# A change to a kernel

A Trainium2 kernel in raw Bass. Each change is traced through the code before it is run; then its result is given, and at the end why.

## The inputs

From the reference program:

~~~python
D_MODEL = 1024
BATCH = 1
SEQ = 1024
DEPTH = 1
CHUNK = 64
Q_BLOCK = 128
HEAD_DIM = 64
N_HEADS_FOX = 8
N_HEADS_DSA = 8
IDX_HEADS = 8
IDX_DIM = 64
TOPK_MAX = 256
ROPE_THETA = 10000.0
N_GROUPS = 4
EXPERTS_PER_GROUP = 8
N_EXPERTS = N_GROUPS * EXPERTS_PER_GROUP
TOP_K_INNER = 2
D_EXPERT = 512
EPS = 1e-6
W_FOX = N_HEADS_FOX * HEAD_DIM
W_DSA = N_HEADS_DSA * HEAD_DIM
IN_SPLITS = (W_FOX, W_FOX, W_FOX, N_HEADS_FOX,
             W_DSA, HEAD_DIM, HEAD_DIM,
             IDX_HEADS * IDX_DIM, IDX_DIM, IDX_HEADS,
             D_MODEL, D_MODEL)
IN_COLS = 3 * W_FOX + N_HEADS_FOX + W_DSA + 2 * HEAD_DIM + IDX_HEADS * IDX_DIM + IDX_DIM + IDX_HEADS + 2 * D_MODEL
N_ATTN_HEADS = 8
N_DELTA_HEADS = 8
ATTN_WIDTH = N_ATTN_HEADS * HEAD_DIM
DELTA_WIDTH = N_DELTA_HEADS * HEAD_DIM
MIX_WIDTH = ATTN_WIDTH + DELTA_WIDTH
DILATED_BRANCHES = ((128, 1), (512, 4), (2048, 16))
PAD_UNIT = 2048
N_BUCKETS = 32
MAX_DISTANCE = 2048
CONV_WIDTH = 4
NEG_INF = -1e30
def setup_inputs(seed=0):
    out = dict(first_inputs(seed))
    for name, value in second_inputs(seed + 1).items():
        if name != "x":
            out[name + "_2"] = value
    return out
def setup_inputs(seed=0):
    import zlib
    import numpy as np
    out = dict(_drawn_inputs(seed))
    spreads = {}
    factors = {'ada_b': 2.975,
     'norm1_g': 5.06,
     'norm2_g': 2.759,
     'b_gate': 8.0,
     'qn_fox': 8.0,
     'kn_fox': 8.0,
     'qn_dsa': 8.0,
     'kn_dsa': 8.0,
     'router_b_grp': 8.0,
     'router_b_exp': 8.0,
     'norm_attn_g_2': 4.325,
     'rel_bias_2': 3.257,
     'delta_norm_g_2': 8.0,
     'norm_ffn_g_2': 3.701}
    for name, (base, spread) in spreads.items():
        noise = np.random.default_rng([zlib.crc32(name.encode()), seed]).standard_normal(out[name].shape)
        drawn = base * np.exp(spread * noise) if base else spread * noise
        out[name] = __import__('jax').numpy.asarray(drawn.astype(out[name].dtype))
    for name, factor in factors.items():
        out[name] = (out[name] * factor).astype(out[name].dtype)
    return out
~~~

## The kernel

This version passes the check below. Parts that the changes do not touch are left out, as marked.

~~~python
from contextlib import ExitStack, contextmanager
import numpy as np
import concourse.bass as bass
from concourse import mybir
P = 128
S = 1024
D = 1024
NT = S // P
KD = D // P
H = 8
DH = 64
W = H * DH
# ... lines 13 to 35 left out
AX = mybir.AxisListType.X
# ... lines 37 to 53 left out
def stage(nc, g):
# ... lines 55 to 57 left out
    while numbers:
        run = sum(1 for n, number in enumerate(numbers) if number == numbers[0] + n)
# ... lines 60 to 77 left out
        last = nc.tensor.matmul(out[:, j:j + 1], row[:, j * P:(j + 1) * P], pick[:, :], start=True, stop=True)
# ... lines 79 to 90 left out
def modulation(nc, g, x_dram, space, aT, o):
    NJ = 6 * D // P
    with stage(nc, g) as ctx:
# ... lines 94 to 96 left out
        row = [aT[:, 2 + b, 0:CH] for b in range(2)]
# ... lines 98 to 116 left out
        for n, v in enumerate([g.d["c"][0], g.d["c_2"][0], g.d["norm1_g"][0], g.d["norm2_g"][0],
# ... lines 118 to 239 left out
def sparse_columns(nc, g, x_dram, o, hT, dqT, dkT, iqT, ikT, dv, wi, scratch, space, aT):
    G = H + 1
    HF = DH // 2
    REST = 3 * DH + 2 * H
    with stage(nc, g) as ctx:
        sb = lambda n, shape, dt=F32: ctx.enter_context(nc.sbuf_tensor("sc_" + n, shape, dt))
        bank = [ctx.enter_context(nc.psum_tensor(f"sc_bank{b}", [P, CH], F32)) for b in range(8)]
# ... lines 247 to 249 left out
        X, Y = ([scratch[:, n * 2 * G * DH:(n + 1) * 2 * G * DH].rearrange("p (s h d) -> p s h d", s=2, d=DH) for n in (b, b + 1)] for b in (0, 2))
# ... lines 251 to 278 left out
        def _(pe):
# ... lines 280 to 293 left out
            def flip_y(t):
                pe.wait_ge(ready, t + 1)
                for n, (s, to) in enumerate(turns):
# ... lines 297 to 300 left out
                    if to is None:
                        for j in range(2):
                            for half in (slice(0, DH), slice(DH, P)):
                                last = nc.tensor.matmul(ps[half, j, :], Y[t % 2][:, j, H, :], g.ident[:, :], start=True, stop=True)
                    else:
                        for j in range(H // 2):
                            last = nc.tensor.transpose(ps[:, j, :], Y[t % 2][:, s, 2 * j:2 * j + 2, :].rearrange("p h d -> p (h d)"), g.ident[:, :])
# ... lines 308 to 320 left out
        def _(act):
# ... lines 322 to 336 left out
            def copy_y(t):
                cols = slice(t * P, (t + 1) * P)
                for n, (s, to) in enumerate(turns):
# ... lines 340 to 348 left out
            for t in range(NT):
# ... lines 350 to 352 left out
                nc.scalar.copy(X[t % 2][:, 0, H, :], bank[4][:, 0:DH])
                nc.scalar.copy(dv[:, t, :], bank[4][:, DH:2 * DH])
                nc.scalar.copy(X[t % 2][:, 1, H, :], bank[4][:, 2 * DH:3 * DH])
                nc.scalar.copy(wi[:, t, :], bank[4][:, 3 * DH:REST]).then_inc(rest_copied, 1)
                act.wait_ge(dq_done, t + 1)
                nc.scalar.copy(X[t % 2][:, 0, 0:H, :], bank[2][:, :].rearrange("p (h d) -> p h d", d=DH)).then_inc(dq_copied, 1)
# ... lines 359 to 365 left out
                nc.scalar.copy(X[t % 2][:, 1, 0:H, :], bank[3][:, :].rearrange("p (h d) -> p h d", d=DH)).then_inc(iq_copied, 1)
# ... lines 367 to 370 left out
        def _(dve):
# ... lines 372 to 379 left out
            def rotate(t, s):
                a, b = X[t % 2][:, s, :, 0:HF], X[t % 2][:, s, :, HF:DH]
                to = Y[t % 2][:, s, :, :]
# ... lines 383 to 390 left out
            for t in range(NT):
                mine = X[t % 2][:, 0, :, :]
# ... lines 393 to 418 left out
    columns = [C_FQ, C_FK, C_FV] + list(range(C_GATE, N1, CH))
# ... lines 420 to 443 left out
def choose(nc, g, iqT, ikT, mask, hT, wi, space, aT):
    HALF = [slice(0, DH), slice(DH, P)]
    with stage(nc, g) as ctx:
# ... lines 447 to 455 left out
        row = [sb(f"row{b}", [P, CH]) for b in range(2)]
        one = sb("one", [P, 1])
# ... lines 458 to 467 left out
        columns, vectors, tasks, shares, left = side_work()
# ... lines 469 to 472 left out
        gates = [i for i, (n, t) in enumerate(tasks) if columns[n] >= C_GATE]
# ... lines 474 to 476 left out
        def _(sp):
            sp.dma_start(gate_bias[:, :], row_bcast(g.d["b_gate"][0], 2 * D)).then_inc(bias_loaded, 16)
            for i, (n, t) in enumerate(tasks):
# ... lines 480 to 490 left out
        def _(pe):
# ... lines 492 to 511 left out
            for u, (t, p) in enumerate(pairs):
# ... lines 513 to 515 left out
                for c in range(0, w_, CH):
                    n = min(CH, w_ - c)
                    for a in range(2):
                        last = nc.tensor.matmul(s_ps[a][:, c // CH, 0:n], iqT[HALF[a], p, t * P:(t + 1) * P], ikT[HALF[a], c:c + n], start=True, stop=True)
# ... lines 520 to 523 left out
        def _(act):
# ... lines 525 to 533 left out
            for u, (t, p) in enumerate(pairs):
# ... lines 535 to 616 left out
def attending(nc, g, dqT, dkT, dv, wi, mask, space, dsa, aT):
    PAIRS = H // 2
    HALF = [slice(0, DH), slice(DH, P)]
    with stage(nc, g) as ctx:
        sb = lambda n, shape, dt=F32: ctx.enter_context(nc.sbuf_tensor("ad_" + n, shape, dt))
        qk = space[:, 0:NT * 2 * W].rearrange("p (t n) -> p t n", n=2 * W)
        qkT = qk.rearrange("p t (s h n) -> p t s h n", s=2, n=P)
        by_head = lambda a: a.rearrange("p (h d) -> p h d", d=DH)
# ... lines 625 to 630 left out
        lf, tmp, before = (space[:, 13 * D + 3 * P + n * NT * H:13 * D + 3 * P + (n + 1) * NT * H].rearrange("p (t h) -> p t h", h=H) for n in range(3))
        F = space[:, 14 * D - NT * H:14 * D].rearrange("p (h t) -> p h t", t=NT)
# ... lines 633 to 663 left out
        groups, sums, lines, turn_group, share_group, n = [], None, None, {}, [], 0
        for u, (fox, t, ps) in enumerate(units):
# ... lines 666 to 688 left out
        smalls += [(gcol[half, s:s + 1], g.d[name][0].rearrange("(d u) -> d u", u=1)) for s, name in enumerate(("qn_fox", "kn_fox")) for half in HALF]
        block = ctx.enter_context(nc.Block())
        @block.sync
        def _(sp):
# ... lines 693 to 698 left out
            sp.dma_start(qk, rows(g.d["proj1"])[:, :, C_FQ:C_FQ + 2 * W]).then_inc(qk_loaded, 16)
# ... lines 700 to 722 left out
        def _(pool):
            pool.wait_ge(qk_loaded, 16)
            for t in range(NT):
                if t >= 2:
                    pool.wait_ge(q_reduced, t - 1)
                nc.gpsimd.tensor_tensor(square[t % 2], qk[:, t, :], qk[:, t, :], ALU.mult).then_inc(squared, 1)
            pool.wait_ge(q_inverted, 1)
            for t in range(NT):
                nc.gpsimd.tensor_tensor(by_head(qk[:, t, :]), by_head(qk[:, t, :]), q_stat[:, t, :].unsqueeze(2).broadcast_to([P, 2 * H, DH]), ALU.mult).then_inc(normed, 1)
# ... lines 732 to 743 left out
        def _(pe):
# ... lines 745 to 747 left out
            def scores(u):
# ... lines 749 to 755 left out
                for i, p in enumerate(ps):
                    for c in range(0, w, CH):
                        n = min(CH, w - c)
                        for a in range(2):
                            q = qkT[HALF[a], t, 0, p, :] if fox else dqT[HALF[a], p, t * P:(t + 1) * P]
                            k = qkT[HALF[a], c // P:(c + n) // P, 1, p, :] if fox else dkT[HALF[a], c:c + n]
# ... lines 762 to 765 left out
            def flips(u, n, first, blocks):
                pe.wait_ge(exped, 2 * pairs_before[u] + blocks[-1][0] + 1)
                room(n)
                for b, (i, j) in enumerate(blocks):
# ... lines 770 to 778 left out
            def values(u):
# ... lines 780 to 787 left out
                for n, p in enumerate(ps):
                    for j in range(t + 1):
                        for a in range(2):
                            h = 2 * p + a
                            to = v[:, j, h * DH:(h + 1) * DH] if fox else dv[:, j, :]
                            last = nc.tensor.matmul(o_ps[T % 2][HALF[a], p, :], to, eT[u % 2][:, (2 * n + a) * (t + 1) + j, :], start=j == 0, stop=j == t)
# ... lines 794 to 813 left out
            for u in range(U):
                if u + 1 < U:
                    scores(u + 1)
                for i, group in enumerate(groups[u]):
# ... lines 818 to 883 left out
        def _(dve):
# ... lines 885 to 916 left out
            for u in range(U):
# ... lines 918 to 947 left out
                if U_REDUCE <= u < U_REDUCE + NT:
                    t = u - U_REDUCE
                    dve.wait_ge(squared, t + 1)
                    nc.vector.tensor_reduce(q_stat[:, t, :], by_head(square[t % 2]), AX, ALU.add).then_inc(q_reduced, 1)
# ... lines 952 to 983 left out
NG, EG, NE, F = 4, 8, 32, 512
# ... lines 985 to 991 left out
HALF = P // 2
# ... lines 993 to 997 left out
def joining(nc, g, space, dsa, aT):
# ... lines 999 to 1001 left out
    with stage(nc, g) as ctx:
        sb = lambda n, shape, dt=F32: ctx.enter_context(nc.sbuf_tensor("jn_" + n, shape, dt))
        duo = [ctx.enter_context(nc.psum_tensor(f"jn_duo{b}", [P, 2, CH], F32)) for b in range(4)]
        bank = [duo[b // 2][:, b % 2, :] for b in range(8)]
# ... lines 1006 to 1021 left out
        both = sb("both", [P, NT, 2, NE])
# ... lines 1023 to 1034 left out
        CHUNKS, Q = 6 * D // CH, 32
        acc, acc_turned = sb("acc", [P, CH]), sb("acc_turned", [P, CH])
        parts, same_row = sb("parts", [P, CHUNKS, CH // Q]), sb("same_row", [P, Q])
# ... lines 1038 to 1121 left out
        def _(pe):
# ... lines 1123 to 1221 left out
            for q in range(P // Q):
                some = parts[:, :, :].rearrange("p n (j q) -> p (n j) q", q=P // Q)[:, :, q]
                last = nc.tensor.matmul(bank[4][q * Q:(q + 1) * Q, 0:CHUNKS * CH // P], same_row[:, :], some, start=True, stop=True)
            last.then_inc(summed, 1)
            bias_lines(1)
            for n, columns in enumerate((range(2 * EARLY), range(2 * EARLY, 2 * NT))):
# ... lines 1228 to 1342 left out
        def _(dve):
# ... lines 1344 to 1349 left out
            V.tensor_reduce(same_row[:, :], g.ident[:, :].rearrange("p (a i) -> p i a", i=Q), AX, ALU.add).then_inc(rows_same, 1)
# ... lines 1351 to 1376 left out
            def weigh(at, t, ks=range(KD)):
                if (at, t) in chunk_at:
# ... lines 1379 to 1393 left out
                    V.tensor_reduce(parts[:, n, :], acc_turned[:, :].rearrange("p (b i) -> p b i", i=Q), AX, ALU.add).then_inc(folded, 1)
# ... lines 1395 to 1446 left out
            chain(V.memset(ahead[:, 0, NE // 2:NE], HALF / P))
# ... lines 1448 to 1490 left out
            chain(TS(taken_off[:, :], size_rank[:, :], NE // 4 - 0.5, float(HALF), ALU.is_lt, ALU.mult))
# ... lines 1492 to 1549 left out
def experts(nc, g, ctx, space, dsa, aT, duo, affine, affine_loaded, merged, tiles):
# ... lines 1551 to 1559 left out
    act_s, act_t = (dsa[:, 7 * D + n * F:7 * D + (n + 1) * F] for n in range(2))
# ... lines 1561 to 1589 left out
        last = turns_but(sp, 1)
        more = turns_but(sp, 2)
# ... lines 1592 to 1653 left out
        turn(last, final=True)
# ... lines 1655 to 1668 left out
        def gather(at, n, b, where=2):
# ... lines 1670 to 1691 left out
    def tensor(pe):
        last_turn = turns_but(pe, 1)
        pe.sem_inc(y_done, 1)
        def up(places, ps, done):
            wide = P // len(places)
            for k in range(KD):
                for n, place in enumerate(places):
# ... lines 1699 to 1709 left out
        def down(places):
            wide = P // len(places)
            for c in range(0, D, CH):
                for k in range(F // P):
                    for n, place in enumerate(places):
# ... lines 1715 to 1763 left out
        for n, (r, h) in enumerate(lines):
# ... lines 1765 to 1767 left out
    def scalar(act):
# ... lines 1769 to 1777 left out
        with act.Fori(0, turns) as i:
            for b in range(3):
                act.wait_ge(a_done, i * 3 + (b + 1))
                act.wait_ge(acted, i * 3 + b)
                nc.scalar.activation(act_s[:, :], a_ps[:, :], ACT.Silu).then_inc(silu, 1)
# ... lines 1783 to 1794 left out
    def vector(dve):
# ... lines 1796 to 1804 left out
        def activate(n):
            dve.wait_ge(silu, n + 1)
            dve.wait_ge(b_done, n + 1)
            nc.vector.tensor_tensor(act_t[:, :], act_s[:, :], b_ps[:, :], ALU.mult).then_inc(acted, 1)
# ... lines 1809 to 1842 left out
    def did(self, instruction):
        instruction.then_inc(self.sem, 1)
    def wait(self, eng, name, t):
        if t >= 0:
            eng.wait_ge(self.sem, len(self.names) * t + self.names.index(name) + 1)
LEVELS = 5
# ... lines 1849 to 1852 left out
D_START, D_PACE = 53.0, 70.0
LOCAL_AT, LOCAL_STEP = 36.0, 2.25
# ... lines 1855 to 1864 left out
def mixer(nc, g, space):
# ... lines 1866 to 1868 left out
    with stage(nc, g) as ctx:
        sb = lambda n, shape: ctx.enter_context(nc.sbuf_tensor("mx_" + n, shape, F32))
        duo = [ctx.enter_context(nc.psum_tensor(f"mx_duo{b}", [P, 2, CH], F32)) for b in range(4)]
        bank = [duo[b // 2][:, b % 2, :] for b in range(8)]
        by_head = lambda b: b[:, :].rearrange("p (h d) -> p h d", d=DH)
# ... lines 1874 to 1901 left out
        qg, vb, kb, dw, diag, dec = (as_heads(early, n) for n in range(2, 8))
        decT, T_, vnew, o = (as_heads(late, n) for n in range(4))
        M, MT = [as_heads(late, 4 + b) for b in range(2)], [as_heads(late, 6 + b) for b in range(2)]
        qgT, wT = [sb(f"qgT{b}", pairs) for b in range(2)], [sb(f"wT{b}", pairs) for b in range(2)]
        kd, u, qk = ([sb(f"{n}{b}", heads) for b in range(2)] for n in ("kd", "u", "qk"))
        z, ssq = sb("z", heads), sb("ssq", heads)
        state = sb("state", [P, H // 2, DH])
# ... lines 1909 to 1934 left out
        pe_l = Steps(sem("pe_l"), ["kT", "qT", "qgT", "decay", "kk", "qk", "MT"] + [n for l in range(LEVELS) for n in (f"M{l}", f"MT{l}", f"up{l}")
                                  if n not in ("up0", f"MT{LEVELS - 1}")] + [f"up{LEVELS}", "u", "w", "wT"])
        act_l = Steps(sem("act_l"), ["kT", "qgT", "exp", "MT"] + rounds + ["u"])
        dve_l = Steps(sem("dve_l"), ["rhs", "diag", "qT", "sub", "M", "qk", "T"] + [n for l in range(LEVELS) for n in (f"MT{l}", f"up{l}")
                                    if n not in ("up0", f"MT{LEVELS - 1}")] + [f"up{LEVELS}", "w", "wT"])
        pool_l = Steps(sem("pool_l"), ["qg", "kd", "decT"])
        pe_s = Steps(sem("pe_s"), [n + j for j in "01" for n in ("wS", "qS", "kv", "qkv")])
        dve_s = Steps(sem("dve_s"), ["vnew0", "state0", "vnew1", "state1", "squares", "y"])
        act_s = Steps(sem("act_s"), ["o", "root"])
# ... lines 1944 to 1950 left out
        HALF = [slice(0, DH), slice(DH, P)]
# ... lines 1952 to 1958 left out
        at = B_START
# ... lines 1960 to 1971 left out
        kept = [n for n, j in enumerate(jobs) if j[1] in ("qkv", "z", "v")]
        piece = {"qkv": KD, "z": KD // 2, "v": KD // 2, "q": KD // 4, "k": KD // 4}
        place_of = {j[1:]: kept.index(n) for n, j in enumerate(jobs) if n in kept}
        done_by = lambda kind, columns=range(4): max(n for n, j in enumerate(jobs) if j[1] == kind and j[3] in columns) + 1
# ... lines 1976 to 1987 left out
        for unit, (t, ps) in enumerate(order):
# ... lines 1989 to 2003 left out
        local_at = lambda t, n: D_START + D_PACE * t + LOCAL_AT + LOCAL_STEP * n
# ... lines 2005 to 2009 left out
        for a in HALF:
# ... lines 2011 to 2014 left out
        def _(sp):
# ... lines 2016 to 2023 left out
            def halves():
                cols = [C_Z, C_Z + 256, C_VA, C_VA + 256, C_QA, C_QA + 256, C_KA, C_KA + 256]
                for n, c in enumerate(cols):
# ... lines 2027 to 2033 left out
                    else:
                        need = max(i for i, j in enumerate(jobs) if j[1] == "q" and j[3] // 2 == n % 2) + 1
# ... lines 2036 to 2038 left out
            def stores():
                for n, i in enumerate(kept):
# ... lines 2041 to 2105 left out
        def _(pe):
            mm = lambda out, a, b, start=True, stop=True: nc.tensor.matmul(out, a, b, start=start, stop=stop)
            C, X, Y, Z, S_, Q = (by_head(bank[b]) for b in range(2, 8))
# ... lines 2109 to 2121 left out
            def project():
                for n, (at, kind, t, c) in enumerate(jobs):
# ... lines 2124 to 2152 left out
            def table_sums():
# ... lines 2154 to 2158 left out
                for n, sel in enumerate((last_sel[:, 0, :], last_sel[:, 1, :], own[:, :])):
                    last = nc.tensor.matmul(bank[4][:, NT * H * n:NT * H * (n + 1)], sel, flat(tab[:, 0, :, :]), start=True, stop=True)
                last.then_inc(lasts, 1)
            def local():
                for t in range(NT):
                    k_, q_ = (qkv[:, a:a + W] for a in (W, 0))
                    yield local_at(t, 0)
# ... lines 2166 to 2171 left out
                    pe_l.did(last)
# ... lines 2173 to 2175 left out
                    pe_l.did(last)
                    yield local_at(t, 1)
                    pool_l.wait(pe, "qg", t)
                    dve_l.wait(pe, "wT", t - 1)
                    for n in range(4):
                        last = nc.tensor.transpose(Zp[:, n, :], qg[:, 2 * n:2 * n + 2, :].rearrange("p h d -> p (h d)"), g.ident[:, :])
                    pe_l.did(last)
                    yield local_at(t, 2)
                    dve_l.wait(pe, "diag", t)
                    act_l.wait(pe, "kT", t)
                    pe_l.did(mm(flat(X), square_ones[:, :], flat(diag[:, :, :])))
                    yield local_at(t, 3)
                    dve_l.wait(pe, "qT", t)
                    act_l.wait(pe, "qgT", t)
                    for par in range(2):
                        other = 1 - par
                        for hh in range(4):
                            for a in HALF:
                                kk = mm(Y[a, 2 * hh + par, :], dkT[HALF[par], hh, a], dkT[HALF[par], hh, a])
                                kq = mm(Z[a, 2 * hh + other, :], dkT[HALF[other], hh, a], dqT[HALF[other], hh, a])
                        if par == 0:
                            kk.then_inc(kk_even, 1)
                            kq.then_inc(kk_even, 1)
                            pe.wait_ge(kk_even, 2 * (t + 1))
                    pe_l.did(kk)
                    pe_l.did(kq)
                    yield local_at(t, 7)
                    dve_l.wait(pe, "M", t)
                    for h in range(H):
                        for a in HALF:
                            last = mm(X[a, h, :], M[0][a, h, :], g.ident[a, a])
                    pe_l.did(last)
                    for l in range(LEVELS):
                        a_, b_ = M[l % 2], MT[l % 2]
                        yield local_at(t, 9 + 3 * l)
                        if l == 0:
                            act_l.wait(pe, "MT", t)
                        else:
                            act_l.wait(pe, f"M{l - 1}", t)
                            dve_l.wait(pe, f"MT{l - 1}", t)
                        if l == 0:
                            for h in range(H):
                                for a in HALF:
                                    last = mm(X[a, h, :], b_[a, h, :], a_[a, h, :])
                            pe_l.did(last)
                            yield local_at(t, 10)
                            for h in range(H):
                                for a in HALF:
                                    last = mm(Y[a, h, :], a_[a, h, :], b_[a, h, :])
                            pe_l.did(last)
                        elif l < LEVELS - 1:
                            for phase in range(2):
                                for n in range(4):
                                    for r in range(2):
                                        h, to = n + 4 * phase, r ^ phase
                                        xx = mm(X[HALF[to], h, :], b_[HALF[r], h, :], a_[HALF[r], h, :])
                                        h, to = n + 4 * (1 - phase), r ^ (1 - phase)
                                        yy = mm(Y[HALF[to], h, :], a_[HALF[r], h, :], b_[HALF[r], h, :])
                                if phase == 0:
                                    xx.then_inc(first_crossed, 1)
                                    yy.then_inc(first_crossed, 1)
                                    pe.wait_ge(first_crossed, 2 * ((LEVELS - 2) * t + l))
                            pe_l.did(xx)
                            pe_l.did(yy)
                        else:
                            for n in range(4):
                                for r in range(2):
                                    mm(X[HALF[r], n, :], b_[HALF[r], n, :], a_[HALF[r], n, :])
                                    last = mm(Y[HALF[1 - r], n + 4, :], b_[HALF[r], n + 4, :], a_[HALF[r], n + 4, :])
                            pe_l.did(last)
                        if l >= 1:
                            yield local_at(t, 11 + 3 * l)
                            dve_l.wait(pe, f"up{l - 1}" if l > 1 else "T", t)
                            if l == 1:
                                dve_l.wait(pe, "qk", t)
                            for n in range(4):
                                for r in range(2):
                                    mm(Z[HALF[r], n, :], a_[HALF[r], n, :], T_[HALF[r], n, :])
                                    mm(C[HALF[1 - r], n + 4, :], a_[HALF[r], n + 4, :], T_[HALF[r], n + 4, :], stop=False)
                                for r in range(2):
                                    last = mm(C[HALF[1 - r], n + 4, :], g.ident[HALF[r], HALF[r]], T_[HALF[r], n + 4, :], start=False)
                            pe_l.did(last)
                    yield local_at(t, 25)
                    act_l.wait(pe, f"M{LEVELS - 1}", t)
                    dve_l.wait(pe, f"up{LEVELS - 1}", t)
                    for h in range(H):
                        for a in HALF:
                            last = mm(Z[a, h, :], M[LEVELS % 2][a, h, :], T_[a, h, :])
                    pe_l.did(last)
# ... lines 2265 to 2278 stand in the diff
                        last = nc.tensor.transpose(Zp[:, n, :], dw[:, 2 * n:2 * n + 2, :].rearrange("p h d -> p (h d)"), g.ident[:, :])
                    pe_l.did(last)
            def scan():
                kvp = bank[6][:, 0:256].rearrange("p (h d) -> p h d", d=DH)
                for t in range(NT):
                    for j, a in enumerate(HALF):
                        yield scan_at(t, 5 * j)
                        if j == 0:
                            dve_l.wait(pe, "wT", t)
                            dve_s.wait(pe, "state1", t - 1)
                        else:
                            dve_s.wait(pe, "state0", t)
                        if j == 0:
                            act_s.wait(pe, "o", t - 1)
# ... lines 2293 to 2300 stand in the diff
                                pe.wait_ge(state_even, 2 * (2 * t + j + 1))
                        pe_s.did(ws)
                        pe_s.did(qs)
                        yield scan_at(t, 5 * j + 2)
                        dve_s.wait(pe, f"vnew{j}", t)
                        pool_l.wait(pe, "kd", t)
                        for hh in range(4):
                            for par in range(2):
                                last = mm(kvp[HALF[par], hh, :], kd[t % 2][a, 2 * hh + par, :], vnew[a, 2 * hh + par, :])
                        pe_s.did(last)
# ... lines 2311 to 2317 stand in the diff
                    pe.wait_ge(e_copied[n % 2], n // 2)
            def scores(u):
                t, ps = order[u]
                w_ = (t + 1) * P
                if u == 0:
                    pe.wait_ge(copied, len(jobs))
                    dve_l.wait(pe, "wT", NT - 1)
                    act_l.wait(pe, "u", NT - 1)
                else:
                    pe.wait_ge(reduced, 2 * pairs_before[u])
                for i, p in enumerate(ps):
                    for c in range(0, w_, CH):
                        n = min(CH, w_ - c)
                        for a in range(2):
                            last = mm(s_ps[a][:, i + c // CH, 0:n], qT[HALF[a], p, t * P:(t + 1) * P], kT[HALF[a], p, c:c + n])
                            if c + n == w_:
                                last.then_inc(scored[a], 1)
            def flips(u, n, first, blocks):
                pe.wait_ge(exped, 2 * pairs_before[u] + blocks[-1][0] + 1)
                room(n)
                for b, (i, j) in enumerate(blocks):
                    last = nc.tensor.transpose(t_ps[n % 2][:, b, :], part_of(u, i)[:, j * P:(j + 1) * P], g.ident[:, :])
                last.then_inc(flipped, 1)
            def shares(T):
                n = share_group[T]
                pe.wait_ge(inverted, T + 1)
                room(n)
                for p in range(PAIRS):
                    last = nc.tensor.transpose(t_ps[n % 2][:, p, :], share[T % 2][:, p, :], g.ident[:, :])
                last.then_inc(flipped, 1)
            def values(u):
                t, ps = order[u]
                T = row_tile[u]
                pe.wait_ge(e_copied[0], (group_end[u] + 1) // 2)
                pe.wait_ge(e_copied[1], group_end[u] // 2)
                if u == 0:
                    pe.wait_ge(v_loaded[0], 16)
                    pe.wait_ge(v_loaded[1], 16)
                    act_s.wait(pe, "o", NT - 1)
                    dve_s.wait(pe, "state1", NT - 1)
                if opens(u) and T >= 2:
                    pe.wait_ge(taken, T - 1)
                for n, p in enumerate(ps):
                    for j in range(t + 1):
                        for a in range(2):
                            h = 2 * p + a
                            last = mm(o_ps[T % 2][HALF[a], p, :], v[:, j, h * DH:(h + 1) * DH], eT[u % 2][:, (2 * n + a) * (t + 1) + j, :], start=j == 0, stop=j == t)
                last.then_inc(weighted, 1)
            def dense():
                yield scan_at(NT - 1, 0.5)
                scores(0)
                yield scan_at(NT - 1, 5.5)
                scores(1)
            weave(norm(), project(), table_sums(), local(), scan(), dense())
            for unit in range(U):
                if 1 <= unit < U - 1:
                    scores(unit + 1)
                for i, group in enumerate(groups[unit]):
                    flips(unit, *group)
                    if i == min(1, len(groups[unit]) - 1) and unit >= 1:
                        values(unit - 1)
                if unit - 1 in ends:
                    shares(ends.index(unit - 1))
            shares(NT - 1)
            values(U - 1)
        def copy_group(eng, u, i, copy_):
            n, first, blocks = groups[u][i]
            eng.wait_ge(flipped, n + 1)
            if u >= 2:
                eng.wait_ge(weighted, u - 1)
            copy_(eT[u % 2][:, first:first + len(blocks), :], t_ps[n % 2][:, 0:len(blocks), :]).then_inc(e_copied[n % 2], 1)
        @block.scalar
        def _(act):
            def norm():
                chain = g.chain(act)
                for t in range(NT + 1):
                    if t < NT:
                        yield N3_PACE * (t - 1) + 1.0
                        act.wait_ge(n_loaded[t], 16)
                        if t >= 2:
# ... lines 2398 to 2406 left out
                            last = nc.scalar.activation(hT[:, k, (t - 1) * P:t * P], by_pair(bank[2])[:, k, :], ACT.Identity,
                                                        bias=shift[:, k:k + 1], scale=ngain[:, k:k + 1])
                        last.then_inc(n_low, 1)
            def project():
                chain = g.chain(act)
                for n, (at, kind, t, c) in enumerate(jobs):
                    yield at + (3.6 if kind in "zv" else 7.0) + 3.5 * B_STRETCH * (KD // piece[kind] - 1) / 2 * (at >= B_START)
                    act.wait_ge(product, n + 1)
                    ps = bank[n % 2]
                    if kind == "z" and c == 0:
                        nc.scalar.copy(ab[:, t, :], ps[:, 256:ZB])
                    if kind in ("q", "k"):
                        to = qT if kind == "q" else kT
                        nc.scalar.mul(to[:, c, t * CH:(t + 1) * CH], ps[:, :], DH ** -0.5 if kind == "q" else 1.0).then_inc(copied, 1)
                    else:
                        i = kept.index(n)
                        if i >= 4:
                            act.wait_ge(stored[i % 4], 16 * (i // 4))
                        wide_ = CH if kind == "qkv" else 256
                        nc.scalar.copy(out[i % 4][:, 0:wide_], ps[:, 0:wide_]).then_inc(copied, 1)
            def tables():
                chain = g.chain(act)
                yield A_START + 8.0
                act.wait_ge(small, 16 * len(smalls))
                act.wait_ge(to_act, 1)
                chain(nc.scalar.activation(t1[:, :, :], tz[:, :, :], ACT.Abs))
                chain(nc.scalar.activation(t1[:, :, :], t1[:, :, :], ACT.Exp, scale=-1.0))
                nc.scalar.activation(alog[:, :], alog[:, :], ACT.Exp)
                chain(nc.scalar.activation(t1[:, :, :], t1[:, :, :], ACT.Ln, bias=1.0))
                nc.scalar.activation(tab[:, 1, :, :], ab[:, :, 0:H], ACT.Sigmoid).then_inc(from_act, 1)
                yield A_START + 14.0
                act.wait_ge(to_act, 2)
                for n in (2, 3, 5, 6):
                    last = nc.scalar.activation(tab[:, n, :, :], tab[:, n, :, :], ACT.Exp)
                last.then_inc(from_act, 1)
            def conv():
                for t in range(NT):
                    for c in range(3):
                        yield prep_at(t) + 10.0 * c + 5.0
                        act.wait_ge(convolved, 3 * t + c + 1)
                        part_ = qkv[:, c * CH:(c + 1) * CH]
                        nc.scalar.activation(part_, part_, ACT.Silu).then_inc(silued, 1)
                    yield prep_at(t) + 29.0
                    act.wait_ge(p_summed, 2 * t + 2)
                    nc.scalar.activation(pstat[:, :], pstat[:, :], ACT.Sqrt, bias=g.eps[:, :]).then_inc(p_rooted, 1)
            def local():
                for t in range(NT):
                    yield local_at(t, 0.6)
                    pe_l.wait(act, "kT", t)
                    act_l.did(nc.scalar.copy(dkT[:, :, :], by_pair(bank[3])))
                    yield local_at(t, 1.6)
                    pe_l.wait(act, "qgT", t)
                    pe_s.wait(act, "qS1", t - 2)
                    act_l.did(nc.scalar.copy(qgT[t % 2][:, :, :], by_pair(bank[5])))
                    yield local_at(t, 3.6)
                    dve_l.wait(act, "sub", t)
                    nc.scalar.activation(dec[:, :, :], dec[:, :, :], ACT.Exp, scale=-1.0)
                    act_l.did(nc.scalar.activation(decT[:, :, :], decT[:, :, :], ACT.Exp))
                    yield local_at(t, 7.6)
                    pe_l.wait(act, "MT", t)
                    act_l.did(nc.scalar.copy(MT[0][:, :, :], by_head(bank[3])))
                    for l in range(LEVELS):
                        yield local_at(t, 9.6 + 3 * l)
                        pe_l.wait(act, f"M{l}", t)
                        if l < LEVELS - 1:
                            act_l.did(nc.scalar.copy(M[1 - l % 2][:, :, :], by_head(bank[3])))
                        else:
                            nc.scalar.copy(M[1 - l % 2][:, 0:4, :], by_head(bank[3])[:, 0:4, :])
                            act_l.did(nc.scalar.copy(M[1 - l % 2][:, 4:H, :], by_head(bank[4])[:, 4:H, :]))
                    yield local_at(t, 27.6)
                    pe_l.wait(act, "u", t)
                    dve_s.wait(act, "vnew1", t - 2)
                    act_l.did(nc.scalar.copy(u[t % 2][:, :, :], by_head(bank[4])))
            def scan():
                for t in range(NT):
                    late = max(scan_at(t, -3), max(j[0] for j in jobs if j[1] == "z" and j[2] == t) + 14.0)
                    if late < scan_at(t, 9.0):
                        yield late
                        act.wait_ge(z_loaded, 16 * (t + 1))
                        nc.scalar.activation(z[:, :, :], z[:, :, :], ACT.Silu).then_inc(z_ready, 1)
# ... lines 2487 to 2493 stand in the diff
                        nc.scalar.activation(z[:, :, :], z[:, :, :], ACT.Silu).then_inc(z_ready, 1)
                    if t < NT - 1:
                        yield y_at(t) + 2.0
                        root(t)
            def root(t):
                dve_s.wait(act, "squares", t)
                act_s.did(nc.scalar.activation(sstat[:, :], sstat[:, :], ACT.Sqrt, scale=1.0 / DH, bias=g.eps[:, :]))
            def exponentials(u):
                t, ps = order[u]
                T = row_tile[u]
                if T >= 2 and opens(u):
                    act.wait_ge(inverted, T - 1)
                for i in range(2 * len(ps)):
                    act.wait_ge(reduced, 2 * pairs_before[u] + i + 1)
                    nc.scalar.activation(part_of(u, i), part_of(u, i), ACT.Exp, scale=-1.0, bias=nmax[:, 4 * (u % 2) + i:4 * (u % 2) + i + 1],
                                         accum_out=total[:, T % 2, 2 * ps[0] + i:2 * ps[0] + i + 1]).then_inc(exped, 1)
            def copy_share(T):
                n = share_group[T]
                act.wait_ge(flipped, n + 1)
                nc.scalar.copy(share[T % 2], t_ps[n % 2]).then_inc(e_copied[n % 2], 1)
            def dense():
                yield scan_at(NT - 1, 4.5)
                exponentials(0)
            weave(norm(), project(), tables(), conv(), local(), scan(), dense())
            for unit in range(U):
                for i in range(len(groups[unit])):
                    if on_act(unit, i):
                        copy_group(act, unit, i, nc.scalar.copy)
                if unit + 1 < U:
                    exponentials(unit + 1)
                if unit == 0:
                    root(NT - 1)
                if unit - 1 in ends:
                    copy_share(ends.index(unit - 1))
            copy_share(NT - 1)
        @block.gpsimd
        def _(pool):
            def conv():
                yield -10.0
                nc.gpsimd.memset(psq[0:CONV - 1, :, :], 0.0).then_inc(zeroed, 1)
                yield D_START - 1.0
                pool.wait_ge(small, 16 * len(smalls))
                for t in range(NT):
                    for c in range(3):
                        i = 3 * t + c
                        yield prep_at(t) + 10.0 * c
                        pool.wait_ge(x_loaded[i % 2], 16 * CONV * (i // 2 + 1))
                        nc.gpsimd.tensor_tensor(x[i % 2][:, 0:2, :], x[i % 2][:, 0:2, :], taps[:, 0:2, c * CH:(c + 1) * CH], ALU.mult).then_inc(tapped, 1)
            def local():
                for t in range(NT):
                    by = lambda n: tab[:, n, t, :].unsqueeze(2).broadcast_to(heads)
                    head = lambda a: qkv[:, a:a + W].rearrange("p (h d) -> p h d", d=DH)
                    yield local_at(t, 0)
                    if t == 0:
                        pool.wait_ge(tabled, 1)
                    pool.wait_ge(normed, 2 * t + 2)
                    pe_l.wait(pool, "qgT", t - 1)
                    pool_l.did(nc.gpsimd.tensor_tensor(qg[:, :, :], head(0), by(2), ALU.mult))
                    yield local_at(t, 0.5)
                    pe_s.wait(pool, "kv1", t - 2)
                    pool_l.did(nc.gpsimd.tensor_tensor(kd[t % 2][:, :, :], head(W), by(3), ALU.mult))
                    yield local_at(t, 4)
                    act_l.wait(pool, "exp", t)
                    pool_l.did(nc.gpsimd.tensor_tensor(decT[:, :, :], decT[:, :, :], incl[:, :].unsqueeze(1).broadcast_to(heads), ALU.mult))
            def scan():
                for t in range(NT):
                    yield max(scan_at(t, -2), max(j[0] for j in jobs if j[1] == "z" and j[2] == t) + 15.5)
                    pool.wait_ge(z_ready, t + 1)
                    nc.gpsimd.tensor_tensor(z[:, :, :], z[:, :, :], gain[:, :].unsqueeze(1).broadcast_to(heads), ALU.mult).then_inc(z_gained, 1)
            weave(conv(), local(), scan())
        @block.vector
        def _(dve):
            TT, TS, copy, reduce = nc.vector.tensor_tensor, nc.vector.tensor_scalar, nc.vector.tensor_copy, nc.vector.tensor_reduce
            def norm():
                chain = g.chain(dve)
                yield -10.0
                nc.vector.memset(square_ones[:, :], 0.0).then_inc(cleared, 1)
                chain(TS(ngain[:, :], scale, 1.0, None, ALU.add))
                TT(ngain[:, :], ngain[:, :], gains, ALU.mult).then_inc(n_gain, 1)
                dve.wait_ge(cleared, 1)
                for a in HALF:
                    chain(nc.vector.memset(square_ones[a, a], 1.0))
                chain(nc.vector.memset(state[:, :, :], 0.0))
# ... lines 2577 to 2590 left out
            def tables():
# ... lines 2592 to 2617 left out
                for j in range(2):
                    for par in range(2):
                        chain(copy(sd[HALF[par], j, :, :], tab[HALF[par], 5 + j, :, :].rearrange("p t (h r) -> p t h r", r=2)[:, :, :, par]))
                TT(tab[:, 7, :, :], tab[:, 1, :, :], tab[:, 2, :, :], ALU.mult).then_inc(tabled, 1)
                dve.wait_ge(tabled, 1)
            def conv():
                chain = g.chain(dve)
                for t in range(NT):
                    for c in range(3):
                        i = 3 * t + c
                        X, part_ = x[i % 2], qkv[:, c * CH:(c + 1) * CH]
                        yield prep_at(t) + 10.0 * c + 1.0
                        dve.wait_ge(x_loaded[i % 2], 16 * CONV * (i // 2 + 1))
                        chain(TT(X[:, 2:4, :], X[:, 2:4, :], taps[:, 2:4, c * CH:(c + 1) * CH], ALU.mult))
                        chain(TT(X[:, 2, :], X[:, 2, :], X[:, 3, :], ALU.add))
                        yield prep_at(t) + 10.0 * c + 4.0
                        dve.wait_ge(tapped, i + 1)
                        chain(TT(X[:, 0, :], X[:, 0, :], X[:, 1, :], ALU.add))
                        if t >= 1 and c == 0:
                            pe_l.wait(dve, "qT", t - 1)
                            pool_l.wait(dve, "kd", t - 1)
                        TT(part_, X[:, 0, :], X[:, 2, :], ALU.add).then_inc(convolved, 1)
# ... lines 2640 to 2657 left out
            def local():
                chain = g.chain(dve)
                C, X, Y, Z = (by_head(bank[b]) for b in range(2, 6))
                for t in range(NT):
# ... lines 2662 to 2664 left out
                    yield local_at(t, 0)
                    dve.wait_ge(silued, 3 * t + 3)
                    dve.wait_ge(normed, 2 * t + 2)
                    pe_l.wait(dve, "w", t - 1)
                    TT(vb[:, :, :], head(2 * W), by(1), ALU.mult)
                    dve_l.did(TT(kb[:, :, :], head(W), by(7), ALU.mult))
                    dve_l.did(TT(diag[:, :, :], over(fold), by(0), ALU.mult))
                    yield local_at(t, 0.6)
                    pe_l.wait(dve, "qT", t)
                    dve_l.did(copy(dqT[:, :, :], by_pair(bank[4])))
                    yield local_at(t, 2.6)
                    pe_l.wait(dve, "decay", t)
                    chain(TT(dec[:, :, :], X, by(0), ALU.subtract))
                    chain(TS(decT[:, :, :], dec[:, :, :], 0.0, None, ALU.min))
                    dve_l.did(TS(dec[:, :, :], dec[:, :, :], 0.0, None, ALU.max))
                    yield local_at(t, 4.6)
# ... lines 2681 to 2683 left out
                    pe_l.wait(dve, "kk", t)
                    dve_l.did(TT(M[0][:, :, :], Y, dec[:, :, :], ALU.mult))
                    yield local_at(t, 6.6)
                    pe_l.wait(dve, "qk", t)
                    pool_l.wait(dve, "decT", t)
                    pe_s.wait(dve, "qkv1", t - 2)
                    dve_l.did(TT(qk[t % 2][:, :, :], Z, decT[:, :, :], ALU.mult))
                    yield local_at(t, 8.6)
                    act_l.wait(dve, "MT", t)
                    dve_l.did(TT(T_[:, :, :], MT[0][:, :, :], over(fold), ALU.add))
                    for l in range(LEVELS):
                        if l < LEVELS - 1:
                            yield local_at(t, 10.6 + 3 * l)
                            pe_l.wait(dve, f"MT{l}", t)
                            dve_l.did(copy(MT[1 - l % 2][:, :, :], Y))
                        if l >= 1:
                            yield local_at(t, 11.6 + 3 * l)
                            pe_l.wait(dve, f"up{l}", t)
                            TT(T_[:, 0:4, :], T_[:, 0:4, :], Z[:, 0:4, :], ALU.add)
                            dve_l.did(copy(T_[:, 4:H, :], C[:, 4:H, :]))
                    yield local_at(t, 25.6)
                    pe_l.wait(dve, f"up{LEVELS}", t)
                    dve_l.did(TT(T_[:, :, :], T_[:, :, :], Z, ALU.add))
                    yield local_at(t, 28.6)
                    pe_l.wait(dve, "w", t)
                    dve_l.did(copy(dw[:, :, :], X))
                    yield local_at(t, 30.6)
                    pe_l.wait(dve, "wT", t)
                    pe_s.wait(dve, "wS1", t - 2)
                    dve_l.did(copy(wT[t % 2][:, :, :], by_pair(bank[5])))
            def scan():
                chain = g.chain(dve)
                S_ = by_head(bank[6])
                kvp = bank[6][:, 0:256].rearrange("p (h d) -> p h d", d=DH)
                for t in range(NT):
                    for j, a in enumerate(HALF):
                        yield scan_at(t, 5 * j + 1)
                        pe_s.wait(dve, f"wS{j}", t)
                        if j == 0:
                            act_l.wait(dve, "u", t)
                        dve_s.did(TT(vnew[a, :, :], u[t % 2][a, :, :], S_[a, :, :], ALU.subtract))
                        pe_s.wait(dve, f"qS{j}", t)
                        chain(TT(state[:, :, :], state[:, :, :], sd[:, j, t, :].unsqueeze(2).broadcast_to([P, H // 2, DH]), ALU.mult))
                        yield scan_at(t, 5 * j + 3)
                        pe_s.wait(dve, f"kv{j}", t)
                        dve_s.did(TT(state[:, :, :], state[:, :, :], kvp, ALU.add))
# ... lines 2730 to 2735 left out
            def squares(t):
                act_s.wait(dve, "o", t)
                chain(TT(ssq[:, :, :], o[:, :, :], o[:, :, :], ALU.mult))
                dve_s.did(reduce(sstat[:, :], ssq[:, :, :], AX, ALU.add))
            def scaled_by_z(t):
                act_s.wait(dve, "root", t)
# ... lines 2742 to 2797 left out
def ending(nc, g, space):
    FT = g.d["w_gate_2"].shape[2] // P
    R = FT // 2
    G = 2 * R
# ... lines 2802 to 2805 left out
    with stage(nc, g) as ctx:
        sb = lambda n, shape: ctx.enter_context(nc.sbuf_tensor("en_" + n, shape, F32))
        bank = [ctx.enter_context(nc.psum_tensor(f"en_bank{b}", [P, CH], F32)) for b in range(8)]
        by_tile = lambda b: b[:, :].rearrange("p (k n) -> p k n", n=P)
        more, x3 = sb("more", [P, (FT - 16) * S]), sb("x3", [P, NT, D])
# ... lines 2811 to 2866 left out
        load_at = {key: n for n, key in enumerate(loads)}
        a_at = {(m, k): R * n + k for n, m in enumerate((2, 1, 5, 7, 6)) for k in range(R)}
        b_at = {(m, k): R * n + k for n, m in enumerate((4, 1, 3, 7, 6)) for k in range(R)}
# ... lines 2870 to 2876 left out
        def _(sp):
# ... lines 2878 to 2898 left out
            for n, (m, k, (j, half)) in enumerate(loads):
# ... lines 2900 to 3069 left out
        def _(act):
# ... lines 3071 to 3099 left out
            for i in range(G):
                r, s = i // 2, i % 2
                C = [[act_block(a, b, r) if s == 0 else part[:, 2 * a + b, :] for b in range(2)] for a in range(2)]
# ... lines 3103 to 3144 left out
        def _(dve):
# ... lines 3146 to 3221 left out
            for i in range(G):
                r, s = i // 2, i % 2
                C = [[act_block(a, b, r) if s == 0 else part[:, 2 * a + b, :] for b in range(2)] for a in range(2)]
# ... lines 3225 to 3296 left out
            for n, m in enumerate(PASSES[:-1]):
# ... lines 3298 to 3326 left out
    same = i[:, None] // CK == i[None, :] // CK
# ... lines 3328 to 3339 left out
        d, at = S - 1 - j, (j // SPAN, j % SPAN)
# ... lines 3341 to 3347 left out
def program(nc, d):
    with ExitStack() as ctx:
        scratch = lambda name, shape, dt=F32: nc.dram_tensor(name, shape, dt).ap()
# ... lines 3351 to 3374 left out
        with ExitStack() as first:
            aT = first.enter_context(nc.sbuf_tensor("aT", [P, KD, S], F32))
            dsa = first.enter_context(nc.sbuf_tensor("dsa", [P, H // 2 * S + mask_offset(NT)], F32))
# ... lines 3378 to 3402 left out
~~~

## The check

Each version is built for the chip and then run in the instruction-level simulator with its race detector on. The run must end, and the outputs must be finite and agree with the reference within bounds. A version can fail by a data race, a semaphore race, a deadlock, NaN or inf, wrong values, a read of memory that it has not written, or a refusal by the build. The simulator fills memory that was never written with NaN and refuses most reads of bytes that still belong to an earlier tile.

## Change 1, to the kernel above

~~~diff
--- before.py
+++ after.py
@@ -2265,14 +2265,11 @@
                     yield local_at(t, 27)
                     dve_l.wait(pe, f"up{LEVELS}", t)
                     for h in range(H):
-                        for a in HALF:
-                            last = mm(Y[a, h, :], T_[a, h, :], vb[a, h, :])
-                    pe_l.did(last)
-                    yield local_at(t, 28)
-                    for h in range(H):
-                        for a in HALF:
-                            last = mm(X[a, h, :], T_[a, h, :], kb[a, h, :])
-                    pe_l.did(last)
+                        for r, a in enumerate(HALF):
+                            uu = mm(Y[a, h, :], T_[a, h, :], vb[a, h, :])
+                            ww = mm(X[HALF[1 - r], h, :], T_[a, h, :], kb[a, h, :])
+                    pe_l.did(uu)
+                    pe_l.did(ww)
                     yield local_at(t, 30)
                     dve_l.wait(pe, "w", t)
                     for n in range(4):
@@ -2293,8 +2290,8 @@
                         for par in range(2):
                             other = 1 - par
                             for hh in range(4):
-                                ws = mm(S_[a, 2 * hh + par, :], wT[t % 2][HALF[par], hh, a], state[HALF[par], hh, :])
-                                qs = mm(Q[a, 2 * hh + other, :], qgT[t % 2][HALF[other], hh, a], state[HALF[other], hh, :], start=par + hh == 0, stop=False)
+                                ws = mm(S_[a, 2 * hh + par, :], wT[t % 2][HALF[par], hh, HALF[1 - j]], state[HALF[par], hh, :])
+                                qs = mm(Q[HALF[j ^ other], 2 * hh + other, :], qgT[t % 2][HALF[other], hh, a], state[HALF[other], hh, :], start=j + hh == 0, stop=False)
                             if par == 0:
                                 ws.then_inc(state_even, 1)
                                 qs.then_inc(state_even, 1)
@@ -2311,7 +2308,7 @@
                         yield scan_at(t, 5 * j + 3)
                         pe_s.wait(pe, f"qS{j}", t)
                         for h in range(H):
-                            last = mm(Q[a, h, :], qk[t % 2][a, h, :], vnew[a, h, :], start=False, stop=h == H - 1)
+                            last = mm(Q[HALF[j ^ h % 2], h, :], qk[t % 2][a, h, :], vnew[a, h, :], start=False, stop=j == 1 and h >= H - 2)
                         pe_s.did(last)
             def room(n):
                 if n >= 2:
@@ -2487,7 +2484,10 @@
                     yield scan_at(t, 9.0)
                     pe_s.wait(act, "qkv1", t)
                     dve_s.wait(act, "y", t - 1)
-                    act_s.did(nc.scalar.copy(o[:, :, :], by_head(bank[7])))
+                    Q = by_head(bank[7])
+                    for r, a in enumerate(HALF):
+                        nc.scalar.copy(o[a, 1::2, :], Q[HALF[1 - r], 1::2, :])
+                    act_s.did(nc.scalar.copy(o[:, 0::2, :], Q[:, 0::2, :]))
                     if late >= scan_at(t, 9.0):
                         yield late
                         act.wait_ge(z_loaded, 16 * (t + 1))
~~~

### Trace

**Step 1. The diff, hunk by hunk.**
- Hunk 1 merges the u and w products. u stays in `Y[a, h, :]` (bank 4). w moves to `X[HALF[1 - r], h, :]` (bank 3), the opposite half. The `yield local_at(t, 28)` goes. `pe_l` still gets two increments.
- Hunk 2 has ws read `wT` columns `HALF[1 - j]`. qs writes `Q[HALF[j ^ other], ...]` in bank 7, with start at `j + hh == 0`.
- Hunk 3 has the qk product write `Q[HALF[j ^ h % 2], h, :]` and moves its stop flag.
- Hunk 4 replaces one ACT copy of bank 7 into `o` with three.

**Step 2. Does the w swap reach the right rows?** T_ and kb on partitions 0-63 (chunk 0) give w on partitions 64-127 of X, and chunk 1 goes to 0-63. `copy(dw[:, :, :], X)` keeps that. The transpose of `dw` turns partitions into columns, so chunk 0 stands in columns 64-127 of `wT`. For j=0, ws reads `HALF[1]`, which is chunk 0, and writes `S_[HALF[0]]`. For j=1 it reads `HALF[0]`, chunk 1, and writes `S_[HALF[1]]`. u has not moved, so `vnew[a] = u[a] - S_[a]` pairs equal rows. The values hold.

**Step 3. Are the counts and the waits of hunk 1 kept?** The names run "u", "w", "wT", and the increments come on uu, then on ww, the next instruction. The Trainium skill's TensorE page states that matmuls start and complete in program order, so "u" is met with all of Y done and "w" with all of X done. The old readers of both banks were ACT's M4 copies of banks 3 and 4. PE waited for `act_l` M4 at `local_at(t, 25)`, before this point. The removed yield carried no wait.

**Step 4. Row tiles in hunk 1.** uu r=0 is row 0 to partitions 0-63 of bank 4, and uu r=1 is row 64 to 64-127. ww r=0 is row 0 to 64-127 of bank 3, and ww r=1 is row 64 to 0-63. Each bank and half has exactly one row tile through all eight heads. The earlier writers of level 4 used other pairings, but ACT's M4 read, waited for, stands between. This place is clean.

**Step 5. Accumulation bits in bank 7.** At j=0, par=0: other=1, head 1, half 1, start true, so half 1 is cleared. At j=0, par=1: other=0, head 0, half 0, start true, so half 0 is cleared, and nothing of this tile was there yet. The qk product at j=0 adds even heads in half 0 and odd heads in half 1, on the same columns as qs. At j=1 qs has no start: odd heads land in half 0 and even heads in half 1, columns whose bits are still clear, so it overwrites. qk at j=1 adds onto these. The stops at h=6 and h=7 of j=1 fall in half 1 and half 0, once each. Sums are right.

**Step 6. ACT's copies.** Odd heads hold chunk j in half 1-j, and `o[a, 1::2, :]` takes `Q[HALF[1 - r], 1::2, :]`, so chunk r goes back to half r. Even heads are straight. Partitions start at 0 or 64, and the element type is F32. All three follow the waits on qkv1 and "y". The increment sits on the third copy, and the Trainium skill calls ScalarE's queue strict FIFO. The three copies cover all of `o`.

**Step 7. Which row tiles now meet in bank 7?** Before the change, j=0 wrote only half 0 and j=1 only half 1, so no order was needed between the two passes. Now both write both halves.

| Product | Half 0 | Half 1 |
|---|---|---|
| qs, j=0 | row 0 | row 64 |
| qk, j=0 | row 0 | row 0 |
| qs, j=1 | row 64 | row 0 |
| qk, j=1 | row 64 | row 64 |

Half 1 changes row tile from qs0 to qk0, and again from qs1 to qk1; `pe_s.wait(pe, f"qS{j}", t)` stands before qk each time. From tile t to t+1, `act_s.wait(pe, "o", t - 1)` orders the bank. Half 0 changes from row 0 (qk, j=0, heads 0, 2, 4, 6) to row 64 (qs, j=1, par=0, heads 1, 3, 5, 7). Which wait orders that pair?

**Step 8. The waits between qk0 and qs1.** After `pe_s.did(last)` for qkv0, pass j=1 runs `dve_s.wait(pe, "state0", t)`. On DVE, state0 is the add that follows `pe_s.wait(dve, f"kv{j}", t)`. On PE, kv0 is issued before qk0, so state0 can be reached while qk0 still runs. DVE's other scan waits are wS0 and qS0, both earlier. The branch with `act_s.wait(pe, "o", t - 1)` is for j=0 only. `pe.wait_ge(state_even, 2 * (2 * t + j + 1))` comes after the four par=0 pairs, thus after the qs in question has been issued. No wait of the scan names qkv0 before qs1.

**Step 9. Could another woven generator supply the order?** For an early or middle tile, say t=3, a `local` step between `scan_at(t, 3)` and `scan_at(t, 5)` may wait on something that follows a later PE instruction; the schedule function is left out. At t=7 `local` has no later tile: `scores(0)` has waited for `dve_l` wT of NT-1 and for all of `copied`, and is placed at `scan_at(NT - 1, 0.5)`. `scores(1)` is placed at 5.5, after pass j=1 begins at 5. So between 3 and 5 of the last tile the printed PE code has only qk0 and then the state0 wait.

**Step 10. Does queue order suffice here?** The Trainium skill's PSUM page states that different row tiles may not access one bank at the same time and that software must synchronise them. Two such writes into one bank and quadrant raise the collision, or give silently wrong sums. In-order completion does not keep two matmuls on different tiles from overlapping. The sequence is qk0 h=6 (row 0, half 0), qk0 h=7 (row 0, half 1), ws1 (row 0, half 1), qs1 (row 64, half 0). qs1 targets bank 7 half 0, where h=6 wrote from the other row tile, with no semaphore between. Disjoint columns do not help, since the rule is by bank and quadrant.

**Step 11. Is the other bank of the scan affected?** Bank 6 is S_ and kvp. ws0 to kv0 is ordered through vnew0 (DVE waited for wS0), kv0 to ws1 through state0, and par 0 to par 1 by `state_even`. These stay guarded, which makes the bare pair in bank 7 stand out.

**Step 12. Weighing.** The index swaps of u, w, wT, Q and `o` agree, the bits are cleared once per half, and the counts match. The one fault met is the unordered change of row tile in bank 7 half 0 from qk0 to qs1, present on the last tile at least. The remaining doubt is whether the DVE delay behind state0 keeps the two apart in simulated time, should the detector judge by overlap instead of by order. The forecast is a PSUM bank conflict reported as a data race.

Verdict before the run: it fails with a data race (chance of passing: 32 in 100).

### Result

The version failed with a data race.

~~~text
PsumBankConflict: PSUM bank conflict (core 0): PE WRITE(mx_duo3) and the earlier PE WRITE(mx_duo3) both use PSUM bank 7, partitions 0-31, and nothing orders them: the earlier instruction is PE instruction #4733 and engine PE is only synchronized with PE instructions through #4718. PSUM collision: two Tensor Engine matmuls from different row tiles (stationary operands at SBUF partitions 0 and 64, tiling mode 64x64) write the same PSUM bank quadrant (partitions 0-63 and 0-63) without ordering. The PE array runs different row tiles of one tiling mode concurrently; on trn2 this is NRT error 1004 (PSUM_COLLISION) at 4 or more fp32 columns per matmul and silently wrong sums at 1-2 columns.
Prior Instruction I-11390 :  PE Matmult out=[dt.float32@mx_duo3_set+896:[[1024, 64], [1, 64]]] in=[dt.float32@mx_late_set+1408:[[4096, 64], [1, 64]], dt.float32@mx_qk0_set+384:[[512, 64], [1, 64]]] start_tensor_calc=False stop_tensor_calc=False tile_size=(64, 64) tile_position=(0, 0) 
Current Instruction I-11421 :  PE Matmult out=[dt.float32@mx_duo3_set+576:[[1024, 64], [1, 64]]] in=[dt.float32@mx_state_set+16384:[[256, 64], [1, 64]], dt.float32@mx_qgT0_set+32832:[[512, 64], [1, 64]]] start_tensor_calc=False stop_tensor_calc=False tile_size=(64, 64) tile_position=(64, 0) 
~~~

## Trying a fix

Step 10 names this pair. Offset 896 is bank 7, head 6, the qk product of `j=0` (I-11390, row tile 0). Offset 576 is head 1, the first qs of `j=1` (I-11421, row tile 64). PE must wait for its own `qkv0` before that qs.

~~~diff
--- before.py
+++ after.py
@@ -2286,4 +2286,5 @@
                         else:
                             dve_s.wait(pe, "state0", t)
+                            pe_s.wait(pe, "qkv0", t)
                         if j == 0:
                             act_s.wait(pe, "o", t - 1)
~~~

The `qkv0` increment sits on head 7 of the qk product, which completes after head 6, so all of that pass precedes the first qs of `j=1`. The awaited matmul is already issued, so no deadlock arises, and no count changes. The other changes of row tile in banks 6 and 7 already have waits. What remains is a hidden fault in ACT's copies across halves or around left-out lines, which seems unlikely. Chance of passing: 88 in 100.

The patched version passed the check.

The pass confirms that a wait on the j=0 qk product orders the pair, and shows no further fault; the patched version was not run on a chip. The patch cures the fault and keeps every part of the change. It also makes the first ws of `j=1`, which writes bank 6, wait for the qk product. Bank 6 needs no such wait. No hunk was tested alone.

## Why change 1 failed

The rule is the one in the message: different row tiles of one tiling mode may not write one bank quadrant concurrently, and software has to order them. Before the change, j=0 stayed in half 0 of bank 7 and j=1 in half 1, so the pair never shared a quadrant. At 64 columns an overlap on a chip would raise error 1004; whether the DVE delay would always prevent one was not run.

The trace in hindsight. The forecast before the first run was right. Steps 7, 8 and 10 decided it: the row-tile table, the missing wait and the exact pair. The patched version passed with that one wait added.

Step 8 is false in "DVE's other scan waits are wS0 and qS0": the printed code also has `act_l.wait(dve, "u", t)`, which does not order the pair either.

Step 9 rested on the left-out schedule and argued from t=7. The message names `qk0` and `qgT0`, the buffers of an even tile, so the failing run stopped before the last tile. The result settles step 12's doubt: the detector judges by order, so the delay behind state0 does not count.

To carry over. When a change moves matmul outputs to other PSUM halves, list the row tile of each writer per bank and quadrant in issue order, and at each change of row tile within one tiling mode look for an explicit drain or a wait, direct or through another engine, on the completion of the earlier matmul or of one issued after it; a wait on a product issued before that matmul does not serve.
